# A change to a kernel

A Trainium2 kernel in Tile. Each change is traced through the code before it is run; then its result is given, and at the end why.

## The inputs

From the reference program:

~~~python
D_MODEL = 1024
BATCH = 1
SEQ = 1024
DEPTH = 1
ATTN_HEADS = 8
HEAD_DIM = 64
ATTN_WIDTH = ATTN_HEADS * HEAD_DIM
CONV_WIDTH = D_MODEL - ATTN_WIDTH
CONV_KERNEL = 31
D_FF = 2816
FFN_KERNEL = 3
BLOCK_Q = 128
IN_WIDTH = 3 * ATTN_WIDTH + 2 * CONV_WIDTH
EPS = 1e-6
kernel_name = "hybrid_stickbreak_conformer_convffn"
_drawn_inputs = setup_inputs
def setup_inputs(seed: int = 0) -> dict:
    key = jax.random.key(seed)
    ks = jax.random.split(key, 16)
    f32 = jnp.float32
    out_scale = (2.0 * DEPTH) ** -0.5
    def nrm(k, shape, s):
        return jax.random.normal(k, shape, f32) * s
    return {
        "x": jax.random.normal(ks[0], (BATCH, SEQ, D_MODEL), f32),
        "norm1_g": 1.0 + nrm(ks[1], (DEPTH, D_MODEL), 0.02),
        "w_in": nrm(ks[2], (DEPTH, D_MODEL, IN_WIDTH), D_MODEL ** -0.5),
        "q_norm_g": 1.0 + nrm(ks[3], (DEPTH, HEAD_DIM), 0.02),
        "k_norm_g": 1.0 + nrm(ks[4], (DEPTH, HEAD_DIM), 0.02),
        "conv_dw_w": nrm(ks[5], (DEPTH, CONV_KERNEL, CONV_WIDTH), CONV_KERNEL ** -0.5),
        "conv_dw_b": nrm(ks[6], (DEPTH, CONV_WIDTH), 0.01),
        "conv_ln_g": 1.0 + nrm(ks[7], (DEPTH, CONV_WIDTH), 0.02),
        "conv_ln_b": nrm(ks[8], (DEPTH, CONV_WIDTH), 0.01),
        "w_out": nrm(ks[9], (DEPTH, D_MODEL, D_MODEL), D_MODEL ** -0.5 * out_scale),
        "norm2_g": 1.0 + nrm(ks[10], (DEPTH, D_MODEL), 0.02),
        "w_up": nrm(ks[11], (DEPTH, D_MODEL, 2 * D_FF), D_MODEL ** -0.5),
        "ffn_dw_w": nrm(ks[12], (DEPTH, FFN_KERNEL, D_FF), FFN_KERNEL ** -0.5),
        "ffn_dw_b": nrm(ks[13], (DEPTH, D_FF), 0.01),
        "w_down": nrm(ks[14], (DEPTH, D_FF, D_MODEL), D_FF ** -0.5 * out_scale),
    }
def setup_inputs(seed=0):
    import zlib
    import numpy as np
    out = dict(_drawn_inputs(seed))
    spreads = {}
    factors = {'norm1_g': 5.309,
     'q_norm_g': 8.0,
     'k_norm_g': 8.0,
     'conv_dw_b': 8.0,
     'conv_ln_g': 22.666,
     'conv_ln_b': 46.503,
     'norm2_g': 5.506,
     'ffn_dw_b': 32.201}
    for name, (base, spread) in spreads.items():
        noise = np.random.default_rng([zlib.crc32(name.encode()), seed]).standard_normal(out[name].shape)
        drawn = base * np.exp(spread * noise) if base else spread * noise
        out[name] = __import__('jax').numpy.asarray(drawn.astype(out[name].dtype))
    for name, factor in factors.items():
        out[name] = (out[name] * factor).astype(out[name].dtype)
    return out
~~~

## The kernel

This version passes the check below. Parts that the changes do not touch are left out, as marked.

~~~python
from contextlib import ExitStack
import concourse.bass as bass
import concourse.tile as tile
from concourse import mybir
from concourse._compat import with_exitstack
from concourse.masks import make_identity
F32 = mybir.dt.float32
F32R = mybir.dt.float32r
BF16 = mybir.dt.bfloat16
AF = mybir.ActivationFunctionType
ALU = mybir.AluOpType
AX = mybir.AxisListType
PSUM = bass.MemoryType.PSUM
P = 128
S = 1024
D = 1024
NT = S // P
ND = D // P
H = 8
DH = 64
CW = 512
KC = 31
# ... lines 23 to 49 left out
        self.in_turn, self.given, self.taken = in_turn, {}, {}
        self.free = {name: [(0.0, i) for i in range(n)] for name, n in slots.items()}
        self.ops, self.tokens = [], []
    def token(self, name, free=False):
        t = Plan.Token(name)
        if name in self.in_turn and not free:
            t.turn = self.given.get(name, 0)
            self.given[name] = t.turn + 1
        self.tokens.append(t)
        return t
    def held(self, name, index):
        t = Plan.Token(name)
        t.index = index
# ... lines 63 to 65 left out
    def add(self, cost, *args):
        if not isinstance(cost, dict):
            cost, args = {cost: args[0]}, (lambda eng, f=args[1]: f(),) + args[2:]
        op = Plan.Op()
        op.cost, op.emit, op.key = cost, args[0], args[1]
        op.after = list(args[2]) if len(args) > 2 else []
        op.takes = list(args[3]) if len(args) > 3 else []
        op.end, op.engine, op.n, op.kb = None, None, len(self.ops), 512
        self.ops.append(op)
        return op
# ... lines 76 to 90 left out
        at = {e: busy.get(e, 0.0) for e in ("PE", "ACT", "DVE", "POOL", "SP")}
# ... lines 92 to 105 left out
        low = 0
# ... lines 107 to 176 left out
):
# ... lines 178 to 186 left out
    def f32(ap):
        return ap.bitcast(F32)
    cst = ctx.enter_context(tc.tile_pool(name="cst", bufs=1))
    ps_ctx = ExitStack()
    ps_ = ps_ctx.enter_context(tc.tile_pool(name="ps", bufs=1, space=PSUM, reuse_waits="tile"))
    def bank(token, shape, name, dt=F32):
        return ps_.tile(shape, dt, tag=f"{token.name}{token.index}", name=name)
    dram = ctx.enter_context(tc.tile_pool(name="dram", bufs=1, space=bass.MemoryType.DRAM))
    x_part = [dram.tile([P, D], F32, tag=f"xp{t}", name=f"x_part{t}") for t in range(NT)]
    conv_d = [dram.tile([P, 2, ND // 2, S // 2], F32, tag=f"conv{n}", name=f"conv_d{n}") for n in range(2)]
    x2_d = [dram.tile([P, D], F32, tag=f"x2{t}", name=f"x2_d{t}") for t in range(NT)]
    act_d = [dram.tile([P, S], F32, tag=f"act{f}", name=f"act_d{f}") for f in range(NF)]
    def const(shape, dt, name):
        return cst.tile(shape, dt, tag=name, name=name)
    const([P, 8], F32, "pad")
# ... lines 202 to 209 stand in the diff
    ident_r = const([P, P], F32R, "ident_r")
    nc.vector.tensor_copy(ident_r, made)
    ident = f32(ident_r)
    zero_b = const([P, P], BF16, "zero_b")
    nc.vector.memset(zero_b, 0.0)
# ... lines 215 to 220 left out
    at, n_rows = {}, 0
    for name, size in sizes:
        at[name] = n_rows
# ... lines 224 to 232 left out
        nc.gpsimd.tensor_scalar(dst, sums, scale, EPS, op0=ALU.mult, op1=ALU.add)
# ... lines 234 to 237 left out
    def mm3(ps, a_hi, a_lo, b_hi, b_lo, first, last):
        nc.tensor.matmul(ps, a_hi, b_hi, start=first, stop=False)
        nc.tensor.matmul(ps, a_hi, b_lo, start=False, stop=False)
        nc.tensor.matmul(ps, a_lo, b_hi, start=False, stop=last)
    HS = S // 2
    junk = const([P, DH], F32, "junk")
    qkv_ctx = ExitStack()
    qkvp = qkv_ctx.enter_context(tc.tile_pool(name="qkvp", bufs=1, reuse_waits="tile"))
# ... lines 246 to 254 left out
    hp0 = in_ctx.enter_context(tc.tile_pool(name="hp0", bufs=1, side="right", reuse_waits="tile"))
    hp = hp_ctx.enter_context(tc.tile_pool(name="hp", bufs=1, side="right", reuse_waits="tile"))
    cp = conv_ctx.enter_context(tc.tile_pool(name="cp", bufs=1, side="right", reuse_waits="tile"))
    n_whl, n_raw_of = [0], [0]
    def whl(shape, dt, name, index=None):
# ... lines 260 to 263 left out
    def raw(shape, dt, name, index=None):
# ... lines 265 to 268 left out
    def wide(token, shape, name, dt=F32):
# ... lines 270 to 274 left out
    for i in range(8):
        wp.tile([P, D], F32, tag=f"whl{i}", name=f"whl_first{i}")
    for i in range(4):
        convp.tile([P, S], F32, tag=f"co{i}", name=f"co_first{i}")
    for i in range(4):
        cp.tile([P, KC - 1 + S], F32, tag=f"pad{i}", name=f"pad_first{i}")
    def squares(token, name):
        return cp.tile([P, 512], F32, tag=f"squares{token.index}", name=name)
    h_hi, h_lo = [], []
# ... lines 284 to 296 stand in the diff
    def part_of(big_tile, i, words):
        return big_tile[:, i * words:(i + 1) * words]
    def in_order(start_at):
        last = {}
        for ins in nc.cur_bb.bb.instructions[start_at:]:
            if ins.engine in ORDERED:
                if ins.engine in last:
                    tc.add_manual_dep(ins, last[ins.engine].name, mybir.DependencyInfo(
# ... lines 305 to 308 left out
    for i in range(16):
        nc.tensor.matmul(idle, ident_b, zero_b.unsqueeze(1).to_broadcast([P, 4, P]), start=True, stop=True)
    done, big, nbs, ones_of, qkv = {}, {}, [None] * 4, [], {}
# ... lines 312 to 314 left out
        return op
    def norm_in(t, x, at_):
        xt = xs[t // 2][:, t % 2, :]
# ... lines 318 to 324 stand in the diff
        r.users += [c]
        h_ready[t] = []
        for i in range(2):
            s = plan.token("s")
            def turn(i=i, s=s):
                d["pt", i] = bank(s, [P, 4, P], f"hT{t}_{i}")
                for k in range(4):
                    nc.tensor.transpose(d["pt", i][:, k, :], xt[:, (4 * i + k) * P:(4 * i + k + 1) * P], ident)
# ... lines 333 to 335 left out
            e = add("DVE", 690, lambda i=i, where=where: nc.vector.tensor_tensor(
                h_lo[t // 4][where], d["pt", i], f32(h_hi[t // 4][where]), op=ALU.subtract), T(at_ + 1), [b])
# ... lines 338 to 341 left out
    def weights(name, srcs, shape, at_, key=None):
        d, room = {}, plan.token("wt")
        room.only = (2, 3) if name.startswith("glu") and key is not None else (0, 1)
# ... lines 345 to 349 left out
        def high():
            d["hi"], d["lo"] = [whl([P] + shape, F32R, f"{part}_{name}", r.index) for part, r in zip(("hi", "lo"), d["rooms"])]
            nc.scalar.copy(d["hi"], d["raw"])
        x = add("SP", 3500, load, T(at_ - LEAD_LOAD) if key is None else key, [], [room])
        a = add("ACT", 1060, high, T(at_ - LEAD_W), [x], d["rooms"])
        b = add({"DVE": 1300, "POOL": 2450}, lambda eng: (nc.vector if eng == "DVE" else nc.gpsimd).tensor_tensor(
            d["lo"], d["raw"], f32(d["hi"]), op=ALU.subtract), T(at_ - LEAD_W + 0.5), [a])
# ... lines 357 to 359 left out
    def project_weights(part, blk, at_, keys_=(None, None)):
# ... lines 361 to 367 left out
            d["sq"], d["rs"] = [small.tile([P, 8], F32, tag=f"{tag}8_{r.index}", name=f"{tag}_{name}") for tag in ("sq", "rs")]
# ... lines 369 to 381 left out
    def project(part, blk, ws, pairs, ats):
        done.setdefault((part, blk), [])
        for pair, at_ in zip(pairs, ats):
# ... lines 385 to 389 left out
                    def products(i=i, kk=kk, tok=tok, d=d, o=o, n=n, pair=pair):
                        if (part, blk) not in qkv:
                            qkv[part, blk] = qkvp.tile([P, NT, 256], F32, tag=f"{part}{blk}", name=f"{part}{blk}")
                        if i == kk == 0:
                            d["ps"] = bank(o, [P, 2, 256], f"{part}{blk}_{pair}")
                        w = ws[kk]
                        for k in range(4 * kk, 4 * kk + 4):
                            mm3(d["ps"][:, i, :], h_hi[n][:, k, tok], h_lo[n][:, k, tok], w["hi"][:, k % 4, :], w["lo"][:, k % 4, :],
                                k == 0, k == ND - 1)
# ... lines 399 to 403 left out
            def dst(d=d, pair=pair):
                return qkv[part, blk][:, 2 * pair:2 * pair + 2, :]
            if part == "v":
                a = add({"ACT": 590, "DVE": 690}, lambda eng, d=d, dst=dst: (nc.scalar.copy if eng == "ACT" else nc.vector.tensor_copy)(
                    dst(), d["ps"]), T(at_ + 6), [m])
                o.users += [a]
                done[part, blk] += [a]
                continue
            done[part, blk].append(normalized(f"{part}{blk}_{pair}", d, o, m, lambda dst=dst: dst().rearrange("p t c -> p (t c)"), at_ + 6))
    HALF = (KC - 1) // 2
    NE = HALF + HS
    conv_done, co, co_tokens = [], {}, [plan.token("wt", free=True) for c in range(3)]
# ... lines 416 to 425 stand in the diff
    def glu(c, ws, ats, conv_at, conv_to):
        nbt, d = plan.token("nb"), {}
        bodies = []
        def clear():
            d["pad"] = cp.tile([P, KC - 1 + S], F32, tag=f"pad{nbt.index}", name=f"cpad{c}").rearrange("p (e t) -> p e t", e=2)
            nc.gpsimd.memset(d["pad"][:, :, :HALF], 0.0)
        first = add("POOL", 150, clear, T(ats[0]), [], [nbt])
        for n, at_ in zip(range(2), ats):
            gate = None
            for j, part in enumerate("ba"):
                o, m = plan.token("o"), None
                e = {}
                for k in range(ND):
                    def products(k=k, part=part, o=o, e=e, n=n):
                        if k == 0:
                            e["ps"] = bank(o, [P, 512], f"glu_{part}{c}_{n}")
                        hi, lo = ws[part]["hi"], ws[part]["lo"]
                        mm3(e["ps"], hi[:, k, :], lo[:, k, :], h_hi[n][:, k, :], h_lo[n][:, k, :], k == 0, k == ND - 1)
# ... lines 444 to 456 left out
                    f = add("DVE", 690, lambda e=e, body=body, apart=apart: nc.vector.tensor_tensor(body(), apart(), body(), op=ALU.mult), T(at_ + 11), [m, gate])
                    bodies.append(f)
                o.users += [f]
        xsum, cacc, za, zb = [plan.token(name) for name in ("xsum", "cacc", "z", "z")]
        def both_sums(eng):
            d["xs"], d["c"] = scratch(xsum, NE), scratch(cacc, HS)
            (nc.gpsimd if eng == "POOL" else nc.vector).tensor_tensor(d["xs"], d["pad"][:, 0, :], d["pad"][:, 1, :], op=ALU.add)
        def key(i, of):
            return T(conv_at + (conv_to - conv_at) * i / of)
        last = add({"POOL": 1360, "DVE": 700}, both_sums, key(0, 1), bodies + norm_done + params_ready, [xsum, cacc])
# ... lines 467 to 497 left out
            last = add("POOL", 1310, lambda e=e: nc.gpsimd.tensor_tensor(d["c"], d["c"], e["t"], op=ALU.add), key(m, 16), [x, last])
# ... lines 499 to 507 left out
        e1 = add("DVE", 760, lambda: nc.vector.tensor_tensor(d["c"], d["c"], d["a"], op=ALU.subtract), key(1, 1), [last, a, b])
        e2 = add("DVE", 760, lambda: nc.vector.tensor_tensor(out_view()[:, 0, :], d["a"], out_view()[:, 0, :], op=ALU.add), key(1, 1), [first, b, e1])
        e3 = add("DVE", 760, lambda: nc.vector.tensor_tensor(out_view()[:, 1, :], d["c"], d["b"], op=ALU.subtract), key(1, 1), [e1, e2])
# ... lines 511 to 517 left out
    conv_normed, conv_stored = [], [[], []]
    def conv_norm(n, at_):
        half = slice(n * HS, (n + 1) * HS)
        d, normed = {}, []
        for t in range(4):
            s, r = plan.token("s"), plan.token("ln")
            def turn(t=t, s=s):
                d["pt", t] = bank(s, [P, 512], f"ln{n}_{t}")
                for c in range(4):
                    nc.tensor.transpose(d["pt", t][:, c * P:(c + 1) * P], co[c][:, n * HS + t * P:n * HS + (t + 1) * P], ident)
            def stats(t=t, r=r):
                st, d["mv", t], d["rs", t] = [small.tile([P, m], F32, tag=f"{tag}{r.index}", name=f"{tag}{n}_{t}") for tag, m in (("st", 6), ("mv", 2), ("lr", 1))]
# ... lines 530 to 536 stand in the diff
            b = add("DVE", 800, stats, k, [a], [r])
            c = add("POOL", 1450, lambda t=t: rstd(d["rs", t], d["mv", t][:, 1:2], 1.0), k, [b])
            f = add("DVE", 690, normal, k, [c] + conv_normed)
# ... lines 540 to 542 left out
        turned = []
        for c in range(4):
            s, r = plan.token("s"), plan.token("squares")
# ... lines 546 to 552 stand in the diff
            def dst(c=c):
                return co[c][:, half]
            def parts(c=c):
                return [d[part, c // 2][:, c % 2, :] for part in ("hi", "lo")]
            if c % 2 == 0:
                two = [plan.token("nb", free=True) for _ in range(2)]
                stores = []
            def high(c=c, parts=parts, dst=dst, two=two):
                if c % 2 == 0:
                    for part, token in zip(("hi", "lo"), two):
                        d[part, c // 2] = cp.tile([P, KC - 1 + S], F32R, tag=f"pad{token.index}", name=f"conv_{part}{n}_{c}")[:, :S].rearrange(
                            "p (c t) -> p c t", c=2)
                        nbs[token.index] = None
                nc.scalar.copy(parts()[0], dst())
# ... lines 567 to 570 left out
            m = add("POOL", 1310, lambda c=c, dst=dst: nc.gpsimd.tensor_tensor(dst(), dst(), d["gate", c], op=ALU.mult), k, [f])
# ... lines 572 to 575 left out
            e = add({"DVE": 690, "POOL": 1310}, lambda eng, parts=parts, dst=dst: (nc.vector if eng == "DVE" else nc.gpsimd).tensor_tensor(
                parts()[1], dst(), f32(parts()[0]), op=ALU.subtract), k, [h])
# ... lines 578 to 608 left out
        for which, cols, n in (("a", cols_a, n_rows), ("b", cols_b, KC * NC)):
# ... lines 610 to 612 left out
                nc.tensor.transpose(d["pt"][:, :n], rows[which][:n, :], ident[:n, :n])
            a = add("PE", 120, turn, T(30), [x], [s])
            b = add("DVE", 250, lambda cols=cols, n=n, d=d: nc.vector.tensor_copy(cols[:, :n], d["pt"][:, :n]), T(30), [a])
# ... lines 616 to 644 left out
    for part, blk, at_, pairs in (("k", 0, 124, (0, 1, 2, 3)), ("q", 0, 147, (0, 1, 2, 3)), ("v", 1, 170, (2, 3, 0, 1))):
# ... lines 646 to 649 left out
        tok = slice((t % 4) * P, (t % 4 + 1) * P)
        for k in range(ND):
            def products(k=k):
                if k == 0:
                    d["ps"] = bank(o, [P, 512], f"qk{t}")
                if "both" not in qkv:
                    qkv["both"] = both = qkvp.tile([P, NT, 512], F32, tag="qk1", name="qk1")
                    qkv["q", 1], qkv["k", 1] = both[:, :, :256], both[:, :, 256:]
                hi, lo = [w_qk[k // 2][part].rearrange("p k b c -> p k (b c)") for part in ("hi", "lo")]
                mm3(d["ps"], h_hi[t // 4][:, k, tok], h_lo[t // 4][:, k, tok], hi[:, k % 2, :], lo[:, k % 2, :], k == 0, k == ND - 1)
# ... lines 660 to 671 left out
        words = bank(one_token, [P, S // 2], "one")
# ... lines 673 to 681 left out
    def queries_keys(t):
        tok = slice((t % 4) * P, (t % 4 + 1) * P)
# ... lines 684 to 689 left out
            def products(k=k):
                if k == 0:
                    d["ps"] = bank(o, [P, 512], f"qk{t}")
                hi, lo = [w_qk[k // 2][part].rearrange("p k b c -> p k (b c)") for part in ("hi", "lo")]
                mm3(d["ps"], h_hi[0][:, k, tok], h_lo[0][:, k, tok], hi[:, k % 2, :], lo[:, k % 2, :], k == 0, k == ND - 1)
# ... lines 695 to 698 left out
        room = plan.token("squares")
        def square():
            d["sq"], d["rs"] = [small.tile([P, 8], F32, tag=f"{tag}8_{room.index}_", name=f"{tag}_qk{t}") for tag in ("sq", "rs")]
# ... lines 702 to 709 left out
        b = add("DVE", 620, lambda: nc.vector.tensor_reduce(d["sq"], d["squares"].rearrange("p (h d) -> p h d", d=DH), axis=AX.X, op=ALU.add),
                key(0.5), [a])
        c = add("POOL", 1900, lambda: rstd(d["rs"], d["sq"], 1.0 / DH), key(0.5), [b])
        e = add("DVE", 750, scale, key(0.5), [c])
        room.users += [b]
# ... lines 715 to 718 left out
    early, late = {}, {}
    base = 0.0
    def late_room():
# ... lines 722 to 727 stand in the diff
        return big[name]
    def unit(h):
        blk = h // 4
        ready = list(qk_done.values()) if blk else done["k", 0]
        kst, khl = plan.token("kst"), plan.token("khl") if h else plan.token("nb", free=True)
        stage = {}
        def staged():
            if h:
                stage["k"] = part_of(kept("keys"), 0, S)
# ... lines 737 to 740 left out
        def split_op(part, dst, e, key, after, token):
            d = {}
            def high(eng):
                d["t"] = dst().rearrange("p (t a d) -> p t a d", a=2, d=DH)
                d["src"] = qkv[part, blk][:, :, (h % 4) * DH:(h % 4 + 1) * DH]
                if eng == "ACT":
                    nc.scalar.copy(d["t"][:, :, e, :], d["src"])
                else:
                    nc.gpsimd.tensor_scalar(d["t"][:, :, e, :], d["src"], 1.0, 0.0, op0=ALU.mult, op1=ALU.add)
            def low():
                nc.gpsimd.tensor_tensor(d["t"][:, :, 1 - e, :], d["src"], f32(d["t"][:, :, e, :]), op=ALU.subtract)
# ... lines 752 to 755 left out
        for i in range(2):
# ... lines 757 to 761 left out
                    nc.tensor.transpose(d["pt"][:, j * P:(j + 1) * P], keys[:, (4 * i + j) * P:(4 * i + j + 1) * P], ident_r)
            def out_of(eng, i=i, d=d):
                copy = nc.scalar.copy if eng == "ACT" else nc.vector.tensor_copy
# ... lines 765 to 770 left out
        vst = plan.token("vst")
        v2 = split_op("v", lambda: part_of(kept("rest"), vst.index, S), h % 2, base - 1.5, k2 + done["v", blk] + second_used, vst)
        if not blk:
            early["v"], early["all"] = v2, v2 + k2
        return kst, k_ready, vst, v2
    for h, half in [(h, half) for h in range(H) for half in range(2)]:
        blk, c0, e = h // 4, (h % 4) * DH, h % 2
        mine = slice(c0, c0 + DH)
        if half == 0:
            kst, k_ready, vst, v2 = unit(h)
# ... lines 781 to 787 stand in the diff
        def turn(d=d, h=h, half=half, s=s):
            d["pt"] = bank(s, [P, 512], f"qT{h}_{half}")
            for i in range(4):
                nc.tensor.transpose(d["pt"][:, i * P:(i + 1) * P], d["twice"][:, i, :, :].rearrange("p a d -> p (a d)"), ident)
        def q_high(d=d, room=room):
            d["ql"], d["qh"] = part_of(kept("rest"), 4 + room.index, 512), part_of(kept("keys"), 6 + room.index, 512)
# ... lines 794 to 799 stand in the diff
        q_ready = add("DVE", 740, q_low, base - 2.4, [b])
        qd.users += [x, a]
        s.users += [b, q_ready]
        if not blk:
            early["all"] = early["all"] + [x]
        q = d
        i = base
        for g in (2 * half, 2 * half + 1):
            ws = []
            for u in range(2):
# ... lines 810 to 844 left out
                def scan(d=d, o=o, w=w):
                    nb = d["nb"]
                    rev = nb[:, S - 1:o - 1:-1] if o else nb[:, S - 1::-1]
                    nc.vector.tensor_tensor_scan(rev, rev, ones_of[0][:, :w], 0.0, op0=ALU.mult, op1=ALU.add)
                def times(d=d, o=o, w=w):
                    nc.gpsimd.tensor_tensor(d["wt"][:, :w], d["wt"][:, :w], d["nb"][:, o + 1:S + 1], op=ALU.mult)
                a = add("DVE", 130 + 2.1 * w, scan, i - AHEAD_SCAN + 0.3 * u, ones)
                b = add("POOL", 310 + 1.5 * w, times, i - AHEAD_SCAN + 0.3 * u, [a] + twos)
                nbt.users += [b]
                ws.append((b, d, wtt))
            last = None
# ... lines 856 to 895 stand in the diff
                tl.users += [last]
                vst.users += [last]
                for _, _, wtt in ws:
# ... lines 899 to 910 stand in the diff
            i += 0.4 * (g + 1)
        base = i
    C0, C1 = CONV_FROM, CONV_TO
    w_conv, halves, ys, wd = {}, {}, {}, {}
    w_ready, m_made = [], []
    def w_out_rows(k):
        room = plan.token("whl")
        def load():
            if not wd:
                for part, pool in (("hh0", hp0), ("hl0", hp)):
                    wd[part] = pool.tile([P, 4 * S], F32R, tag=part, name=f"w_{part}")
# ... lines 922 to 926 left out
        b = add("DVE", 1300, lambda: nc.vector.tensor_tensor(w_conv[k][1], wd[k], f32(w_conv[k][0]), op=ALU.subtract), C0 + W_SHIFT + 0.1 * k, [a])
        room.users += [x, a, b]
        w_ready.append(b)
    def conv_half(n, k0, k1):
        def key(x):
            return k0 + (k1 - k0) * x
        for t in range(4 * n, 4 * n + 4):
# ... lines 934 to 948 left out
            for nn in range(2):
                o, r, m = plan.token("o"), plan.token("squares"), None
                cols = slice(nn * 512, (nn + 1) * 512)
                for kk in range(4):
                    def products(nn=nn, kk=kk, t=t, d=d, cols=cols, o=o):
                        if kk == 0:
                            d["ps", nn] = bank(o, [P, 512], f"op{t}_{nn}")
                        mm3(d["ps", nn], d["m"][:, 0, kk, :], d["m"][:, 1, kk, :], w_conv[kk][0][:, cols], w_conv[kk][1][:, cols], kk == 0, kk == 3)
# ... lines 957 to 963 left out
                c = add("ACT", 600, out_of, k(nn / 2 + 0.5), [m], [r])
                f = add("POOL", 1290, summed, k(nn / 2 + 0.5), [c, xl])
# ... lines 966 to 970 left out
    for k in range(4):
        w_out_rows(k)
    for n in range(2):
        conv_half(n, C0 + n * (C1 - C0) / 2, C0 + (n + 1) * (C1 - C0) / 2)
    B, w_attn = {}, {}
    def pair_tile(room, name):
        return qkvp.tile([P, 2, D], F32R, tag=("k0", "q0")[room.index], name=name)
    def w_attn_rows(k):
        room, rooms = plan.token("pair"), [plan.token("whl") for _ in range(2)]
        d = {}
        def load():
            d["raw"] = f32(pair_tile(room, f"rawo{k}"))[:, 0, :]
            nc.sync.dma_start(d["raw"], w_out[k * P:(k + 1) * P, :])
        def high():
            w_attn[k] = [whl([P, D], F32R, f"{part}o{k}", r.index) for part, r in zip(("hi", "lo"), rooms)]
            nc.scalar.copy(w_attn[k][0], d["raw"])
        key = WA_FROM + 0.2 * k
        x = add("SP", 4000, load, key - 0.5, early["all"], [room])
        a = add("ACT", 1060, high, key, [x], rooms)
        b = add("DVE", 1300, lambda: nc.vector.tensor_tensor(w_attn[k][1], d["raw"], f32(w_attn[k][0]), op=ALU.subtract), key, [a])
        room.users += [x, a, b]
    def new_block(names, pool, tag):
        t = pool.tile([P, 2 * len(names), 4, HS], F32R, tag=tag, name=f"b{names[0]}")
# ... lines 994 to 1002 left out
    psz, pso = [ps_ctx.enter_context(tc.tile_pool(name=f"ps_{n}", bufs=b, space=PSUM, reuse_waits="tile"))
# ... lines 1004 to 1013 left out
    plan = Plan({"z": 4, "o": 2, "xt": 3, "h2": 2, "v": 2, "m": 2, "t": 1, "small": 4}, in_turn=("xt", "h2", "v", "m", "t"))
    add = plan.add
# ... lines 1016 to 1018 left out
        g2.append(op.tile([P, D], F32, tag="h2", name="g2_row", bufs=2))
        nc.sync.dma_start(g2[0], norm2_g[0].rearrange("(o d) -> o d", o=1).to_broadcast([P, D]))
    def gain_copy(i):
        g2.append(psz.tile([P, 512], F32, tag="z", name=f"g2_{i}"))
# ... lines 1023 to 1029 left out
    def tokens(t, key):
        hr, r = [plan.token(name) for name in ("h2", "small")]
        xr, mr = plan.token("xt"), plan.token("m")
        d = {}
        tok = slice(t * P, (t + 1) * P)
        where = (slice(None), slice(None), slice(t % 4 * P, (t % 4 + 1) * P))
        def load():
            d["x"] = op.tile([P, D], F32, tag="xt", name=f"x2_{t}", bufs=3)
            nc.sync.dma_start(d["x"], x_part[t])
# ... lines 1039 to 1058 stand in the diff
            o.users += [f]
            adds.append(f)
        st = add("SP", 3000, lambda: nc.sync.dma_start(x2_d[t], d["x"]), key, adds)
        xr.users += [st]
        def square():
            d["sq"], d["rs"] = [small.tile([P, 1], F32, tag=f"{tag}{r.index}", name=f"{tag}2_{t}") for tag in ("sq", "rs")]
            d["h"] = op.tile([P, D], F32, tag="h2", name=f"h2_{t}", bufs=2)
            nc.scalar.activation(d["h"], d["x"], AF.Square, accum_out=d["sq"])
# ... lines 1067 to 1069 left out
        for nn in range(2):
            cols = slice(nn * 512, (nn + 1) * 512)
            z = plan.token("z")
            f = add("DVE", 690, lambda nn=nn, cols=cols: nc.vector.scalar_tensor_tensor(
                d["h"][:, cols], d["x"][:, cols], d["rs"], g2[1 + nn], op0=ALU.mult, op1=ALU.mult), key + 0.5, [f] + g2_ready)
            r.users += [f]
            xr.users += [f]
            def turn(nn=nn):
                d["b", nn] = psz.tile([P, 4, P], F32, tag="z", name=f"h2T{t}_{nn}")
# ... lines 1079 to 1088 left out
        def both(name, src, after, lows, raw=None):
            a = add("ACT", 600, lambda: nc.scalar.copy(B[name][0][where], src()), key, after)
            e = add(lows, lambda eng: (nc.vector if eng == "DVE" else nc.gpsimd).tensor_tensor(
                B[name][1][where], (raw or src)(), f32(B[name][0][where]), op=sub), key, [a] + (copies if raw else []))
# ... lines 1093 to 1106 left out
        vr, copies, before = raws["ready", t - 4]
# ... lines 1108 to 1113 left out
        d1 = add("DVE", 690, lambda: nc.vector.tensor_tensor(d["t1"], d["b", 0], d["t1"], op=sub), key, [c3] + before)
        d2 = add("DVE", 690, lambda: nc.vector.tensor_tensor(d["t2"], d["b", 1], d["t1"], op=sub), key, [d1, m2])
# ... lines 1116 to 1176 left out
            def high():
                t = (op.tile([P, 2, 4, P], F32R, tag="m", name=f"a{name}_0", bufs=1) if name == "22" else
                     whl([P, 2, 4, P], F32R, f"a{name}_0"))
                A[name] = (t[:, 0], t[:, 1])
                nc.scalar.copy(A[name][0], src(of))
# ... lines 1182 to 1204 left out
    def up(f, A):
        def product(a, b):
            ps = (pso.tile([P, 512], F32, tag="bank", name=f"u{f}_{a}") if a in ("11", "12") else
                  psz.tile([P, 512], F32, tag="z", name=f"u{f}_{a}"))
            (ah, al), (bh, bl) = A[a], B[b]
            for k in range(4):
# ... lines 1211 to 1217 stand in the diff
        tt(g0, product("12", "21"), v0, op=ALU.add)
        tt(g1, product("S2", "T2"), v0, op=ALU.add)
        tt(v0, product("S3", "T3"), g1, op=ALU.add)
        p5 = product("S1", "T1")
        tt(g1, p5, g1, op=ALU.add)
        tt(v1, p5, v0, op=ALU.add)
        tt(g1, product("S4", "22"), g1, op=ALU.add)
        tt(v0, product("22", "T4"), v0, op=ALU.add)
        nc.scalar.activation(y, g, AF.Identity, scale=par("fw", (KF - 1) * NF + f), bias=par("fb", f))
        for j in range(1, KF):
            nc.vector.scalar_tensor_tensor(y[:, j:], g[:, :S - j], par("fw", (KF - 1 - j) * NF + f), y[:, j:],
                                           op0=ALU.mult, op1=ALU.add)
# ... lines 1230 to 1236 stand in the diff
        up(f, A)
        if f + 1 < NF:
            A = sums_up(f + 1, raw_next)
    raw_slots = [None] * 2 + [(op, "xt", 3)] * 3 + [(op, "v", 2)] * 2 + [(op, "m", 1)]
# ... lines 1241 to 1305 left out
    sums = hp0.tile([P, 4, D], F32, tag="hh0", name="c_1")
    sums = {c: [sums[:, 2 * i + k // 2, k % 2 * HS:(k % 2 + 1) * HS] for k in range(4)] for i, c in enumerate(("11", "21"))}
# ... lines 1308 to 1310 left out
    hp_ctx.close()
    up_ctx = ExitStack()
    dn = up_ctx.enter_context(tc.tile_pool(name="dn", bufs=1, side="right", reuse_waits="tile"))
# ... lines 1314 to 1320 stand in the diff
    for name in ("11", "21", "12", "22"):
        for s in range(4):
            nc.sync.dma_start(sums[name][s], block(x2_d, name, s))
    banks = {}
    for i in range(len(PAIRS)):
        for n, name in enumerate(using):
# ... lines 1327 to 1332 left out
            for s in range(4):
                tok = slice(s * P, (s + 1) * P)
                if begins:
                    banks[which, s] = psz.tile([P, HS], F32, tag="z", name=f"dn{i}_{name}_{s}")
                ps = banks[which, s]
                for j, ((ah, al), (bh, bl)) in enumerate(parts):
                    first, last = begins and j == 0, j == len(parts) - 1
# ... lines 1340 to 1375 left out
~~~

## The check

Each version is built for the chip and then run in the instruction-level simulator with its race detector on. The run must end, and the outputs must be finite and agree with the reference within bounds. A version can fail by a data race, a semaphore race, a deadlock, NaN or inf, wrong values, a read of memory that it has not written, or a refusal by the build. The simulator fills memory that was never written with NaN and refuses most reads of bytes that still belong to an earlier tile. Tile gives a tile its slot at its first write; tiles of one tag take their slots in the order in which the code first writes them, while other ready work may be reordered; a deadlock over slots is found when the kernel is built. The race detector takes semaphore waits and drains, with what follows from them, as order. Queue order serves between TensorE's matmuls and transposes, except in the row-tile case below; on another engine it does not order a compute instruction's write after an earlier compute instruction's read, whatever the distance. It also counts as data races, when nothing orders them, two engines on one PSUM bank and 32-partition quadrant, reads included; two matmuls from different row tiles of one tiling mode into one bank and quadrant; and two Pool instructions in which different Q7 cores both read or both write the same 16 partitions, the cores being counted from each operand's start partition. A wait on an engine's compute instruction covers its earlier compute instructions. Most reads of SBUF or PSUM bytes last written under another tensor's name are refused, padding included.

## Change 1, to the kernel above

~~~diff
--- before.py
+++ after.py
@@ -202,8 +202,11 @@
     small = ctx.enter_context(tc.tile_pool(name="small", bufs=1))
     mix_ctx = ExitStack()
     mixp = mix_ctx.enter_context(tc.tile_pool(name="mixp", bufs=1, reuse_waits="tile"))
-    attn_out = mixp.tile([P, ND // 2, S], F32, tag="attn_out", name="attn_out")
-    made = attn_out[:, 1, :P]
+    attn = [mixp.tile([P, 3, S], F32, tag="attn", name="attn"), mixp.tile([P, S], F32, tag="attn_2", name="attn_first")]
+    ROWS = (0, 1, 3, 2)
+    def attn_row(c):
+        return attn[1] if c == 2 else attn[0][:, ROWS.index(c), :]
+    made = attn_row(1)[:, :P]
     make_identity(nc, made)
     ident_b = const([P, P], BF16, "ident_b")
     nc.vector.tensor_copy(ident_b, made)
@@ -284,13 +287,13 @@
     for n in range(2):
         h_hi.append((hp if n else hp0).tile([P, ND, HS], F32R, tag=f"hh{n}", name=f"h_hi{n}"))
         h_lo.append(hp.tile([P, ND, HS], F32R, tag=f"hl{n}", name=f"h_lo{n}"))
-    g1, sums_b = attn_out[:, 0, :], attn_out[:, 3, S - P:]
+    g1, sums_b = attn_row(0), attn_row(3)[:, S - P:]
     nc.scalar.dma_start(g1, norm1_g.to_broadcast([P, D]))
     warm = const([P, 1], F32, "warm")
     nc.scalar.activation(warm, expo[:, :1], AF.Sigmoid)
-    plan = Plan({"s": 3, "z": 2, "o": 3, "nb": 4, "wt": 5, "tl": 2, "th": 2, "khl": 1, "kst": 2, "vst": 2, "q": 2,
+    plan = Plan({"s": 3, "z": 2, "o": 3, "nb": 4, "wt": 5, "tl": 2, "th": 2, "tld": 1, "thd": 1, "khl": 1, "kst": 2, "vst": 2, "q": 2,
                  "qd": 2, "squares": 1, "whl": 8, "pair": 2, "norm": 4, "xsum": 2, "cacc": 2, "term": 3, "ln": 4, "rs8": 4},
-                in_turn=("nb", "wt", "th", "tl", "kst", "vst", "q", "qd"))
+                in_turn=("nb", "wt", "th", "tl", "thd", "tld", "kst", "vst", "q", "qd"))
     add = plan.add
     def T(us):
         return (us - FIRST_STAGE) / 8.0
@@ -318,7 +321,7 @@
         d, r = {}, plan.token("norm")
         def square():
             d["sq"], d["rs"] = [small.tile([P, 1], F32, tag=f"{tag}{r.index}", name=f"{tag}{t}") for tag in ("sq", "rs")]
-            nc.scalar.activation(attn_out[:, 1 + t % 2, :], xt, AF.Square, accum_out=d["sq"])
+            nc.scalar.activation(attn_row(1 + t % 2), xt, AF.Square, accum_out=d["sq"])
         a = add("ACT", 1300, square, T(at_), [x], [r])
         b = add("POOL", 1450, lambda: rstd(d["rs"], d["sq"], 1.0 / D), T(at_), [a])
         c = add("DVE", 1290, lambda: nc.vector.scalar_tensor_tensor(xt, xt, d["rs"], g1, op0=ALU.mult, op1=ALU.mult), T(at_), [b])
@@ -416,10 +419,12 @@
     for c in range(3):
         co_tokens[c].only = (2 + c,)
     co3_tokens = [plan.held("tl", i) for i in range(2)]
-    z_scratch = {"xsum": 0, "cacc": 2 * NE, "term": 2 * NE + 2 * HS}
+    z_scratch = {"xsum": 0, "cacc": 2 * NE}
     def scratch(token, words):
-        at_ = z_scratch[token.name] + token.index * words
-        return attn_out.rearrange("p c t -> p (c t)")[:, at_:at_ + words]
+        if token.name == "term" and token.index:
+            return part_of(attn[1], token.index - 1, words)
+        at_ = z_scratch[token.name] + token.index * words if token.name != "term" else 2 * NE + 2 * HS
+        return attn[0].rearrange("p c t -> p (c t)")[:, at_:at_ + words]
     def glu_weights(c, at_, key=None):
         return {part: weights(f"glu_{part}{c}", [w_in_k[:, :, base + c * P:base + (c + 1) * P]], [ND, P], at_ + i, key)
                 for i, (part, base) in enumerate((("b", 3 * 512 + CW), ("a", 3 * 512)))}
@@ -530,7 +535,7 @@
                 nc.vector.bn_stats(st, d["pt", t])
                 nc.vector.bn_aggr(d["mv", t], st)
             def normal(t=t):
-                nc.vector.tensor_scalar(attn_out[:, t // 2, t % 2 * 512:(t % 2 + 1) * 512], d["pt", t], d["mv", t][:, 0:1], d["rs", t],
+                nc.vector.tensor_scalar(attn[0][:, t // 2, t % 2 * 512:(t % 2 + 1) * 512], d["pt", t], d["mv", t][:, 0:1], d["rs", t],
                                         op0=ALU.subtract, op1=ALU.mult)
             k = T(at_ + t)
             a = add("PE", 440, turn, k, conv_done, [s])
@@ -546,7 +551,7 @@
             def turn(c=c, s=s):
                 d["pt", c] = bank(s, [P, 512], f"lnT{n}_{c}")
                 for t in range(4):
-                    nc.tensor.transpose(d["pt", c][:, t * P:(t + 1) * P], attn_out[:, t // 2, t % 2 * 512 + c * P:t % 2 * 512 + (c + 1) * P], ident)
+                    nc.tensor.transpose(d["pt", c][:, t * P:(t + 1) * P], attn[0][:, t // 2, t % 2 * 512 + c * P:t % 2 * 512 + (c + 1) * P], ident)
             def gate(c=c, r=r):
                 d["gate", c] = squares(r, f"gate{n}_{c}")
                 nc.scalar.activation(d["gate", c], d["pt", c], AF.Sigmoid, scale=par("lg", c), bias=par("lb", c))
@@ -722,6 +727,17 @@
         if not late:
             late["t"] = qkvp.tile([P, NT, 256], F32, tag="v0", name="late").rearrange("p t c -> p (t c)")
         return late["t"]
+    cleared, on_diagonal = {}, [[], []]
+    def diagonal(blk, name):
+        return part_of(cleared["room", blk], name == "tld", 512)
+    def clear(blk, after, key):
+        def zeros():
+            cleared["room", blk] = (qkvp.tile([P, 2 * D], F32R, tag="k0", name="diagonal_1") if blk else
+                                    mixp.tile([P, S], F32R, tag="attn_2", name="diagonal_0"))
+            for name in ("thd", "tld"):
+                nc.scalar.copy(diagonal(blk, name)[:, :P], zero_b)
+        cleared[blk] = add("ACT", 500, zeros, key, after)
+    clear(0, conv_done, -4.0)
     def kept(name):
         if name not in big:
             big[name] = hp.tile([P, 4 * S], F32R, tag={"keys": "hh1", "rest": "hl1"}[name], name=name)
@@ -781,7 +797,7 @@
         qd, room, s, d = plan.token("qd"), plan.token("q"), plan.token("s"), {}
         def double(d=d, qd=qd, mine=mine, blk=blk, half=half):
             src = qkv["q", blk][:, 4 * half:4 * half + 4, mine]
-            spare = late_room()[:, :S] if blk else attn_out[:, 3, :]
+            spare = late_room()[:, :S] if blk else attn_row(3)
             d["twice"] = part_of(spare, qd.index, 512).rearrange("p (t a d) -> p t a d", a=2, d=DH)
             for a in range(2):
                 nc.sync.dma_start(d["twice"][:, :, a, :], src)
@@ -794,6 +810,8 @@
             nc.scalar.activation(d["qh"], d["pt"], AF.Identity, scale=qgain)
         def q_low(d=d):
             nc.vector.scalar_tensor_tensor(d["ql"], d["pt"], qgain, f32(d["qh"]), op0=ALU.mult, op1=ALU.subtract)
+        if blk not in cleared:
+            clear(blk, early["all"], base - 4.0)
         x = add("SP", 4000, double, base - 4.0, (list(qk_done.values()) if not half else []) + early["v"] if blk else done["q", 0] + conv_done, [qd])
         a = add("PE", 440, turn, base - 2.4, [x] + second_used, [s])
         b = add("ACT", 710, q_high, base - 2.4, [a] + second_used, [room])
@@ -856,40 +874,50 @@
             if g % 2 == 0:
                 po, pd = plan.token("o"), {}
             for sp in range(g + 1):
-                s, th, tl, d = plan.token("s"), plan.token("th"), plan.token("tl"), {}
-                def turned(d=d, g=g, sp=sp, ws=ws, h=h, pd=pd, po=po, s=s):
+                diag = sp == g
+                s, th, tl, d = plan.token("s"), plan.token("thd" if diag else "th"), plan.token("tld" if diag else "tl"), {}
+                def turned(d=d, g=g, sp=sp, ws=ws, h=h, pd=pd, po=po, s=s, diag=diag):
                     if g % 2 == 0 and sp == 0:
                         pd["po"] = bank(po, [P, 2, 256], f"po{h}_{g}")
                     d["pt"] = pt = bank(s, [P, 2, 256], f"wT{h}_{g}_{sp}")
                     for j in range(2):
                         sb = 2 * sp + j
                         for u in range(2):
-                            dst = pt[:, j, u * P:(u + 1) * P]
-                            if sb > 2 * g + u:
-                                nc.tensor.matmul(dst, zero_b, ident_b, start=True, stop=True)
-                            else:
-                                nc.tensor.transpose(dst, ws[u][1]["wt"][:, sb * P:(sb + 1) * P], ident)
-                def high(eng, d=d, th=th):
-                    d["th"] = part_of(big["rest"], 6 + th.index, 512).rearrange("p (j t) -> p j t", j=2)
-                    (nc.scalar.copy if eng == "ACT" else nc.vector.tensor_copy)(d["th"], d["pt"])
-                def low(d=d, h=h, g=g, sp=sp, tl=tl):
+                            if sb <= 2 * g + u:
+                                nc.tensor.transpose(pt[:, 1 - j if diag else j, u * P:(u + 1) * P], ws[u][1]["wt"][:, sb * P:(sb + 1) * P], ident)
+                def made(part):
+                    return part.rearrange("p j t -> p (j t)")[:, P:]
+                def high(eng, d=d, th=th, diag=diag, blk=blk, made=made):
+                    d["th"] = (diagonal(blk, "thd") if diag else part_of(big["rest"], 6 + th.index, 512)).rearrange("p (j t) -> p j t", j=2)
+                    copy = nc.scalar.copy if eng == "ACT" else nc.vector.tensor_copy
+                    if diag:
+                        copy(made(d["th"]), made(d["pt"]))
+                    else:
+                        copy(d["th"], d["pt"])
+                def low(d=d, tl=tl, diag=diag, blk=blk, made=made):
+                    if diag:
+                        d["tl"] = diagonal(blk, "tld").rearrange("p (j t) -> p j t", j=2)
+                        nc.vector.tensor_tensor(made(d["tl"]), made(d["pt"]), f32(made(d["th"])), op=ALU.subtract)
+                        return
                     if "tl" not in big:
                         big["tl"] = convp.tile([P, 2, 2, 256], F32R, tag="co3", name="tl")
                     d["tl"] = big["tl"][:, tl.index]
                     nc.vector.tensor_tensor(d["tl"], d["pt"], f32(d["th"]), op=ALU.subtract)
-                def products(d=d, g=g, sp=sp, pd=pd, vst=vst):
+                def products(d=d, g=g, sp=sp, pd=pd, vst=vst, diag=diag):
                     for j in range(2):
                         sb = 2 * sp + j
                         vs = part_of(big["rest"], vst.index, S)[:, sb * P:(sb + 1) * P]
-                        nc.tensor.matmul(pd["po"][:, g % 2, :], vs, d["th"][:, j, :], start=sb == 0, stop=False)
-                        nc.tensor.matmul(pd["po"][:, g % 2, :], vs, d["tl"][:, j, :], start=False, stop=sb == 2 * g + 1)
+                        for part in ("th", "tl"):
+                            nc.tensor.matmul(pd["po"][:, g % 2, :], vs, d[part][:, 1 - j if diag else j, :], start=sb == 0 and part == "th",
+                                             stop=sb == 2 * g + 1 and part == "tl")
                 k = i + 0.15 * sp
                 takes_po = g % 2 == 0 and sp == 0
-                a = add("PE", 435, turned, k, [ws[0][0], ws[1][0]] + ([] if takes_po else [po_taken]), [s] + ([po] if takes_po else []))
+                a = add("PE", 330 if diag else 435, turned, k, [ws[0][0], ws[1][0]] + ([] if takes_po else [po_taken]), [s] + ([po] if takes_po else []))
                 if takes_po:
                     po_taken = a
-                b = add({"ACT": 600, "DVE": 690}, high, k, [a], [th])
-                c = add("DVE", 680, low, k, [b], [tl])
+                b = add({"ACT": 490, "DVE": 555} if diag else {"ACT": 600, "DVE": 690}, high, k, [a, cleared[blk]], [th])
+                c = add("DVE", 550 if diag else 680, low, k, [b], [tl])
+                on_diagonal[blk] += [b, c]
                 last = add("PE", 480, products, k, [c] + v2 + ([last] if last else []))
                 s.users += [b, c]
                 th.users += [last, c]
@@ -899,12 +927,16 @@
                     wtt.users += [a]
             if g % 2:
                 pa, pb = slice(e * DH, (e + 1) * DH), slice((1 - e) * DH, (2 - e) * DH)
-                dst = attn_out[pa, h // 2, half * 512:(half + 1) * 512]
-                def copied(dst=dst, pd=pd, pb=pb):
-                    nc.scalar.copy(dst, pd["po"].rearrange("p a t -> p (a t)")[pb, :])
+                def dst(h=h, half=half, pa=pa):
+                    return attn_row(h // 2)[pa, half * 512:(half + 1) * 512]
+                def copied(dst=dst, pd=pd, pb=pb, h=h):
+                    if h == 4 and len(attn) < 3:
+                        attn.append(True)
+                        attn[1] = mixp.tile([P, S], F32, tag="attn_2", name="attn_last")
+                    nc.scalar.copy(dst(), pd["po"].rearrange("p a t -> p (a t)")[pb, :])
                 def summed(dst=dst, pd=pd, pa=pa):
-                    nc.vector.tensor_tensor(dst, pd["po"].rearrange("p a t -> p (a t)")[pa, :], dst, op=ALU.add)
-                a = add("ACT", 580, copied, i + 0.3, [last, prev_last] + conv_normed)
+                    nc.vector.tensor_tensor(dst(), pd["po"].rearrange("p a t -> p (a t)")[pa, :], dst(), op=ALU.add)
+                a = add("ACT", 580, copied, i + 0.3, [last, prev_last] + conv_normed + (on_diagonal[0] if blk else []))
                 b = add("DVE", 690, summed, i + 0.3, [a])
                 po.users += [a, b]
             prev_last = last
@@ -1039,20 +1071,23 @@
         def m_high():
             d["m"] = (op.tile([P, 2, 4, P], F32R, tag="m", name=f"m{t}", bufs=1) if mr.index else
                       raw([P, 2, 4, P], F32R, f"m{t}", 0))
-            nc.scalar.copy(d["m"][:, 0], attn_out[:, :, tok])
+            nc.scalar.copy(d["m"][:, 0, 3], attn[1][:, tok])
         xl = add("SP", 4000, load, key - 2, [], [xr])
         adds = []
-        a = add("ACT", 600, m_high, key, [], [mr])
-        b = add({"DVE": 700, "POOL": 1330}, lambda eng: (nc.vector if eng == "DVE" else nc.gpsimd).tensor_tensor(
-            d["m"][:, 1], attn_out[:, :, tok], f32(d["m"][:, 0]), op=ALU.subtract), key, [a])
+        a = add("ACT", 250, m_high, key, [], [mr])
+        b = [add({"DVE": 260, "POOL": 460}, lambda eng: (nc.vector if eng == "DVE" else nc.gpsimd).tensor_tensor(
+            d["m"][:, 1, 3], attn[1][:, tok], f32(d["m"][:, 0, 3]), op=ALU.subtract), key, [a])]
+        a = add("ACT", 480, lambda: nc.scalar.copy(d["m"][:, 0, :3], attn[0][:, :, tok]), key, [a])
+        b += [add({"DVE": 560, "POOL": 1000}, lambda eng: (nc.vector if eng == "DVE" else nc.gpsimd).tensor_tensor(
+            d["m"][:, 1, :3], attn[0][:, :, tok], f32(d["m"][:, 0, :3]), op=ALU.subtract), key, [a])]
         for nn in range(2):
             o = plan.token("o")
             cols = slice(nn * 512, (nn + 1) * 512)
             def products(nn=nn, cols=cols):
                 d["ps", nn] = pso.tile([P, 512], F32, tag="bank", name=f"opa{t}_{nn}")
                 for kk in range(4):
-                    mm3(d["ps", nn], d["m"][:, 0, kk, :], d["m"][:, 1, kk, :], w_attn[kk][0][:, cols], w_attn[kk][1][:, cols], kk == 0, kk == 3)
-            m = add("PE", 2730, products, key, [b], [o])
+                    mm3(d["ps", nn], d["m"][:, 0, kk, :], d["m"][:, 1, kk, :], w_attn[ROWS[kk]][0][:, cols], w_attn[ROWS[kk]][1][:, cols], kk == 0, kk == 3)
+            m = add("PE", 2730, products, key, b, [o])
             ops_done.append(m)
             f = add("DVE", 690, lambda nn=nn, cols=cols: nc.vector.tensor_tensor(d["x"][:, cols], d["ps", nn], d["x"][:, cols], op=ALU.add), key, [m, xl])
             mr.users += [m]
@@ -1211,7 +1246,7 @@
                 mm3(ps, ah[:, k, :], al[:, k, :], bh[:, k, :], bl[:, k, :], k == 0, k == 3)
             return ps
         tt = nc.vector.tensor_tensor
-        g, v = gv[:, f % 2, :], gv[:, 2 + f % 2, :]
+        g, v = gv[f % 2], gv[2 + f % 2]
         y = op.tile([P, S], F32, tag="h2", name=f"y{f}", bufs=2)
         g0, g1, v0, v1 = g[:, :HS], g[:, HS:], v[:, :HS], v[:, HS:]
         nc.scalar.copy(v0, product("11", "11"))
@@ -1230,7 +1265,8 @@
         nc.scalar.activation(y, y, AF.Silu)
         tt(y, v, y, op=ALU.mult)
         nc.sync.dma_start(act_d[f], y)
-    gv = mixp.tile([P, 4, S], F32, tag="attn_out", name="gv")
+    gv = mixp.tile([P, 3, S], F32, tag="attn", name="gv")
+    gv = [gv[:, k, :] for k in range(3)] + [mixp.tile([P, S], F32, tag="attn_2", name="gv_3")]
     for f in range(NF):
         if f + 1 < NF:
             raw_next = load_up(f + 1)
@@ -1314,7 +1350,7 @@
     def quarters(tiles):
         return [t[:, k * HS:(k + 1) * HS] for t in tiles for k in range(2)]
     sums["12"] = quarters([op.tile([P, D], F32, tag="h2", name=f"c12_{k}", bufs=2) for k in range(2)])
-    sums["22"] = quarters([gv[:, k, :] for k in (0, 2)])
+    sums["22"] = quarters([gv[0], gv[2]])
     def block(src, name, s):
         t = s + 4 * (name[0] == "2")
         return src[t][:, HS:] if name[1] == "2" else src[t][:, :HS]
~~~

### Trace

1. The hunks, in order.
 - Allocation: `attn_out` [P,4,S] becomes tag `attn` [P,3,S] plus tag `attn_2` [P,S], with `ROWS` and `attn_row`.
 - `g1` and `sums_b` move. The plan gains `thd` and `tld`, one slot each, in turn.
 - `norm_in` squares go to `attn_row(1 + t % 2)`.
 - `scratch`: terms 1 and 2 go to `attn_2`.
 - `conv_norm` uses rows 0 and 1 of `attn[0]`, in two hunks.
 - `clear`/`diagonal`: new tiles `diagonal_0` (tag `attn_2`) and `diagonal_1` (pool `qkvp`, tag `k0`).
 - `double`: the spare becomes `attn_row(3)`, and block 1 is cleared there.
 - Attention: the diagonal PSUM halves are swapped, zero matmuls are removed and copies are shortened.
 - Output: `attn_last` on `attn_2` at head 4.
 - `tokens`: the `m` split is done in two parts.
 - `up` and the down sums: `gv` becomes a list over the two tags.

2. Row mapping. `attn_row(0)`, `(1)` and `(3)` give rows 0, 1 and `ROWS.index(3)` = 2 of `attn[0]`; `attn_row(2)` gives `attn[1]`. In `tokens`, `d["m"][:, 0, :3]` holds channel rows 0, 1, 3, and index 3 holds row 2. `w_attn[ROWS[kk]]` visits 0, 1, 3, 2. Each product meets its own weights. Total words are 3072 + 1024, the former 4096, so there is no growth.

3. Does scratch stay in bounds? NE = 15 + 512 = 527. `xsum` takes 0 to 1053, `cacc` 1054 to 2077, and term 0 starts at 2078. A term is added to `d["c"]`, which has HS = 512 words, so term 0 ends at 2589 of 3072. Terms 1 and 2 occupy 0..511 and 512..1023 of `attn_first`. `sums_b` is 2944..3071 and meets none of them. Closed by `return part_of(attn[1], token.index - 1, words)`.

4. The zeros. On the diagonal sp = g, so `sb` = 2g + j. With j = 0 both u pass `sb <= 2 * g + u`, filling slot 1, words 256..511. With j = 1 only u = 1 passes, filling slot 0, words 128..255. Words 0..127 of that PSUM tile are never written. Are they read? `made` takes `[:, P:]`, for both the copy and the subtraction, so they are not. Words 0..127 of `thd` and `tld` in SBUF are written by `nc.scalar.copy(diagonal(blk, name)[:, :P], zero_b)`, and `high` follows `cleared[blk]`. Products read slot `1 - j`. Trip g = 0: j = 0 `th` starts, j = 1 `tl` stops. Trip g = 3: the start is at sp = 0 (`sb` = 0), the stop at `sb` = 7. The values close.

5. Operands. `zeros` is a ScalarE copy, SBUF bf16 to an SBUF F32R tile. The diagonal copies read PSUM on ScalarE or VectorE; `low` has one PSUM input, and the Trainium skill's PSUM page permits VectorE at most one tensor input from PSUM. `m`'s POOL alternative has SBUF operands only. Nothing illegal appears.

6. Tag `attn_2` in time: `attn_first`, `diagonal_0`, `attn_last`, `gv_3`.
 - `clear(0, conv_done, -4.0)` follows the convolutions, which hold the last terms.
 - `attn_last` is made in `copied` at h = 4. `on_diagonal[0]` lists only the writers `b` and `c`; can a head 3 product still come later? `thd` has one slot in turn, and `th.users += [last, c]`. Head 4's g = 1 diagonal takes `thd` only after all earlier products, and `copied` waits for that g's `last`. Closed.
 - `dst()` is evaluated after `attn[1]` is replaced. Heads 4 and 5 write both partition halves and both column halves, so every word read in `tokens` is written under `attn_last`.

7. `double` in block 0 uses `attn_row(3)`, row 2 of `attn[0]`, while heads 0 to 3 write rows 0 and 1. Block 1 uses `late_room()`. Heads 6 and 7 write `attn_row(3)` after block 0's doubles have been read. Tile orders these. Closed.

8. Tag `k0` in time. `qkvp` has `bufs=1`. The tiles are the block 0 keys, then `diagonal_1`, and also `pair_tile`, `tag=("k0", "q0")[room.index]`, for `rawo{k}`. `clear(1, early["all"], base - 4.0)` takes `k0` after block 0's readers. The size fits: 2·D = 2048 words against NT·256 = 2048.

 Is `diagonal_1` finished before a `rawo` tile takes the slot? The load in `w_attn_rows` is `add("SP", 4000, load, key - 0.5, early["all"], [room])`. `early["all"]` grows only under `if not blk`, so it names block 0 work alone. `pair` is unrelated to `thd`. `on_diagonal[1]` is collected, but the only reader is `(on_diagonal[0] if blk else [])`, in `copied`. So no printed dependency places the load after the block 1 diagonals. It becomes ready at the same point as `clear(1, ...)`.

9. Keys. Each head advances `base` by 0.4·(1+2+3+4) = 4.0. At h = 4 `base` = 16, so the clear has key 12. The last head starts at 28, and its g = 3 starts at 28 + 0.4·6 = 30.4; its diagonal sp = 3 has key 30.85. `diagonal_1` is therefore used from about 12 to about 31. The value of `WA_FROM` and the planner's choice among ready operations are left out. The load's prerequisite is block 0 work only, which permits the weights to load under block 1's attention.

10. If a `rawo` in `k0` is emitted inside that interval, what follows? Either order is bad.
 - `diagonal_1` first: the `rawo` DMA needs the slot, whose release needs every access of `diagonal_1`, later heads' diagonal products included. `nc.scalar.copy(w_attn[k][0], d["raw"])` waits on that DMA. `in_order` adds manual dependencies between neighbouring instructions of the engines in `ORDERED` (its definition is left out). If ScalarE or VectorE is in it, later diagonal `high` or `low` work stands behind the weight copy or subtraction. These diagonals must run before the slot is released: a cycle.
 - `rawo` first: `zeros` needs `rawo`'s release, hence the weight copy and subtraction. If these are planned behind diagonal work, that work waits on `cleared[1]`, and the cycle closes again.
 Only a `rawo` placed wholly before the clear or wholly after the last diagonal product avoids it. Four rows go through two `pair` rooms, so `k0` is likely to be visited more than once.

11. Remaining places. In `tokens`, `b` is a list of both subtractions and `products` waits on `b`, so all four `m` rows are ready in both parts. `gv[f % 2]` and `gv[2 + f % 2]` cover indices 0 to 3; `sums["22"]` uses `gv[0]` and `gv[2]`, the former rows. Both close. Dropping the zero matmuls leaves no PSUM word read unwritten, by step 4.

12. Weighing. Rows, zeros, scratch and `attn_2` hold. The one open fault is tag `k0`, shared by `diagonal_1` and the `w_attn` staging with no dependency between them. It would appear as a cycle over a slot at build time, before any value or race is examined. It is not certain, because `WA_FROM` and the planner's rule are left out: a load planned after the last diagonal would pass. The gating by block 0 work and the unused `on_diagonal[1]` make a deadlock the more probable forecast.

Verdict before the run: it deadlocks (chance of passing: 40 in 100).

### Result

The version deadlocked.

~~~text
DeadlockException: Deadlock detected!
Tile rawo3_4868 (needed by I-4869, InstDMACopy from kernel.py::1015) is waiting for a slot of tag 'q0' of pool 'qkvp' (bufs=1); all of that tag's slots are held by rawo1_4699.
Tile rawo0_4697 (needed by I-4698, InstDMACopy from kernel.py::1015) is waiting for a slot of tag 'k0' of pool 'qkvp' (bufs=1); all of that tag's slots are held by diagonal_1_3449.
Tile z7_6_0_4752 (needed by I-4753, InstMatmult from kernel.py::842) is waiting for a slot of tag 'z0' of pool 'ps' (bufs=1); all of that tag's slots are held by z7_5_0_4710.
If the tiles on a line above must be live at the same time, raise bufs= for their tag or give some of them another tag.
  line 1407, in kernel: with _tile.TileContext(nc, schedule_with_timeline_sim=True) as tc:
~~~

## Trying a fix

Steps 8 to 10 found this fault. The message confirms it: `rawo0_4697` waits for `k0`, held by `diagonal_1_3449`. `rawo3_4868` waits behind `rawo1_4699` on `q0`, and head 7's `z7_6_0_4752` behind `z7_5_0_4710`. The staging needs two rooms outside `k0`.

~~~diff
--- before.py
+++ after.py
@@ -1005,5 +1005,5 @@
     for n in range(2):
         conv_half(n, C0 + n * (C1 - C0) / 2, C0 + (n + 1) * (C1 - C0) / 2)
-    B, w_attn = {}, {}
+    B, w_attn, raw_rows = {}, {}, {}
     def pair_tile(room, name):
         return qkvp.tile([P, 2, D], F32R, tag=("k0", "q0")[room.index], name=name)
@@ -1012,5 +1012,7 @@
         d = {}
         def load():
-            d["raw"] = f32(pair_tile(room, f"rawo{k}"))[:, 0, :]
+            if not raw_rows:
+                raw_rows["t"] = qkvp.tile([P, 2, D], F32R, tag="q0", name="rawo")
+            d["raw"] = f32(raw_rows["t"])[:, room.index, :]
             nc.sync.dma_start(d["raw"], w_out[k * P:(k + 1) * P, :])
         def high():
~~~

Each staged row fills only 1024 of a tile's 2048 words, so one tile on `q0` holds both `pair` rooms. The plan's costs, tokens and order stay the same, and Tile orders each reload after the reads of its half. `k0` is left to `diagonal_1` during attention, so no weight load waits for head 7 to release `k0`. No space is added. The risks are a left-out user of `pair_tile` and a later fault hidden by the deadlock; passing is likely. Chance of passing: 80 in 100.

The patched version passed the check.

The run confirms that the patch cures the fault for the check: both staging rooms stay, in one tile on `q0`. "The staging needs two rooms outside `k0`" is too strong, since loads kept until after the last diagonals would also do. Given up are separate slots: `q0` is released only when both halves have been read. `pair_tile` has no printed caller left. The patched version was not run on a chip.

## Why change 1 failed

A one-slot tag is released only after the last access of the tile that holds it, so an operation that writes the next tile of that tag waits for that access, and nothing that the access needs may stand behind that operation. The rule comes from the slots: a planned order that puts the holder's remaining work behind the next tile's readers cannot be met.

Before the change the last occupant of `k0` ahead of the staging was block 0's keys, and their readers were finished under `early["all"]`, which the load awaited. The link through an in-order engine stays likely, as its code is left out.

On a chip. The build stops while the instructions are being ordered, so no program exists and nothing reaches a chip.

The trace in hindsight. The forecast was right. Step 8 decided it, by setting `diagonal_1` beside the staging on `k0`; step 10's first order, `diagonal_1` before `rawo`, is the one the message shows.

One sentence of step 10 is too strong: "Only a `rawo` placed wholly before the clear or wholly after the last diagonal product avoids it." By the step's own mechanism the cycle needs diagonal work behind the weight copy or subtraction, so a load that merely waits for the slot, with that copy and subtraction after the last diagonal `high` and `low`, need not close it. Step 10's in-order link and step 9's placing of the load rested on left-out lines; the result settles that the load was issued too early, while the engine link stays likely.

Step 6's release argument for `attn_2` is not contradicted: the message names no tile of that tag, and the patched version passes with `on_diagonal` as the change left it.

To carry over. When a change gives a one-slot tag a new, longer-lived tile, list every later tile of that tag and check that no access of the new tile is ordered behind that later tile's first write or what waits on it. A dependency on the new tile's last accesses secures this, and so does another tag; one on the former occupant's readers does not.
